# A change to a kernel

A Trainium2 kernel in raw Bass. Each change is traced through the code before it is run; then its result is given, and at the end why.

## The inputs

From the reference program:

~~~python
D_MODEL = 1024
BATCH = 1
SEQ = 256
DEPTH = 2
CHUNK = 64
Q_BLOCK = 128
RMS_EPS = 1e-6
LN_EPS = 1e-5
ROPE_THETA = 500000.0
ROPE_FRACTION = 4
DIFF_HEADS = D_MODEL // 256
DIFF_HEAD_DIM = 64
DIFF_WIDTH = DIFF_HEADS * 2 * DIFF_HEAD_DIM
CONV_CHANNELS = D_MODEL - DIFF_WIDTH
CONV_WIDTH = 31
SSM_CHANNELS = D_MODEL // 4
SSM_GROUP = 16
SSM_GROUPS = SSM_CHANNELS // SSM_GROUP
SSM_STATE = 64
DT_MIN = 1e-3
DT_MAX = 1e-1
MLA_V_DIM = 128
MLA_HEADS = (D_MODEL - SSM_CHANNELS) // MLA_V_DIM
MLA_NOPE_DIM = 128
MLA_ROPE_DIM = 64
MLA_Q_RANK = D_MODEL // 4
MLA_KV_RANK = D_MODEL // 8
MLA_ROPE_THETA = 10000.0
D_FF = -(-8 * D_MODEL // (3 * 256)) * 256
EVEN_IN = 3 * DIFF_WIDTH + 2 * CONV_CHANNELS
ODD_IN = SSM_CHANNELS + MLA_Q_RANK + MLA_KV_RANK + MLA_ROPE_DIM
GRID_W = 64
CTX_LEN = 256
HEAD_DIM = 64
NA_HEADS = 8
NA_WIN_H = 8
NA_WIN_W = 16
GQA_Q_HEADS = 8
GQA_KV_HEADS = 2
GQA_REP = GQA_Q_HEADS // GQA_KV_HEADS
NA_WIDTH = NA_HEADS * HEAD_DIM
EPS = 1e-6
def setup_inputs(seed=0):
    out = dict(first_inputs(seed))
    for name, value in second_inputs(seed + 1).items():
        if name != "x":
            out[name + "_2"] = value
    return out
def setup_inputs(seed=0):
    import zlib
    import numpy as np
    out = dict(_drawn_inputs(seed))
    spreads = {}
    factors = {'l0_mix_post': 2.814,
     'l0_subln': 3.302,
     'l0_conv_ln_g': 3.852,
     'l0_conv_ln_b': 3.678,
     'l0_ffn_pre': 3.1,
     'l0_ffn_post': 4.4,
     'l1_mix_pre': 4.204,
     'l1_mix_post': 5.059,
     'l1_a_re': 8.0,
     'l1_a_im': 2.829,
     'l1_log_dt': 3.027,
     'l1_b_re': 4.218,
     'l1_b_im': 3.778,
     'l1_c_re': 3.853,
     'l1_c_im': 4.103,
     'l1_b_glu': 8.0,
     'l1_q_norm': 8.0,
     'l1_kv_norm': 5.542,
     'l1_ffn_pre': 4.02,
     'l1_ffn_post': 6.093,
     'b_mod_2': 5.56,
     'norm1_2': 8.0,
     'na_rpb_2': 8.0,
     'q_gain_2': 8.0,
     'k_gain_2': 8.0,
     'norm2_2': 5.361,
     'final_norm_2': 2.82}
    for name, (base, spread) in spreads.items():
        noise = np.random.default_rng([zlib.crc32(name.encode()), seed]).standard_normal(out[name].shape)
        drawn = base * np.exp(spread * noise) if base else spread * noise
        out[name] = __import__('jax').numpy.asarray(drawn.astype(out[name].dtype))
    for name, factor in factors.items():
        out[name] = (out[name] * factor).astype(out[name].dtype)
    return out
~~~

## The kernel

This version passes the check below. Parts that the changes do not touch are left out, as marked.

~~~python
from contextlib import ExitStack
import numpy as np
import concourse.bass as bass
from concourse import mybir
F32 = mybir.dt.float32
F32R = mybir.dt.float32r
I32 = mybir.dt.int32
ALU = mybir.AluOpType
ACT = mybir.ActivationFunctionType
AX_X = mybir.AxisListType.X
P = 128
D = 1024
# ... lines 13 to 47 left out
VCOL, NV = columns(VEC)
RCOL, NR = columns(ROW)
CCOL, NC = columns(CON)
# ... lines 51 to 121 left out
class Plan:
# ... lines 123 to 127 left out
    def gemm(self, name, w, widths, at=None, pair=None, halves=1, modulated=(), k_groups=None):
# ... lines 129 to 134 left out
        tiles, col, rows = [], 0, w.shape[0] // P
# ... lines 136 to 160 left out
        for _ in range(n):
# ... lines 162 to 174 left out
def build(nc, a, out):
# ... lines 176 to 223 left out
    EARLY = [*AHEAD, "mix_x1"]
# ... lines 225 to 234 left out
    with ExitStack() as stack:
        def sb(name, shape, dt=F32, st=stack):
            return st.enter_context(nc.sbuf_tensor(name, shape, dt))
        def sem(name):
            return stack.enter_context(nc.semaphore(name))
        ones, avg = sb("ones", [P, P]), sb("avg", [P, P])
        con = sb("con", [P, NC])
        vec = sb("vec", [P, NV])
# ... lines 243 to 346 left out
        bank = [stack.enter_context(nc.psum_tensor(f"bank{i}", [P, 512], F32)) for i in range(8)]
# ... lines 348 to 352 left out
        gub, gub0 = bank[4:6], bank[0:2]
        def C_(name):
            return con[:, CCOL[name][0]:CCOL[name][1]]
        def V_(name, k=None):
            s, e = VCOL[name]
            return vec[:, s:e] if k is None else vec[:, s + k:s + k + 1]
        def R_(name):
            return row[:, RCOL[name][0]:RCOL[name][1]]
        ident = C_("ident")
# ... lines 362 to 383 left out
        lsq, lsd, lrs = scalars(4), scalars(4), scalars(4)
        gsq, gsd, grs = scalars(20), scalars(20), scalars(20)
        nscale, csilu, gcol = scalars(8), scalars(16), scalars(8)
        dt, mag, th, th16, kf, cs, sn, fre, fim, t8a, t8b, den = (scalars(8) for _ in range(12))
        ki = scalars(8).bitcast(I32)
# ... lines 389 to 395 stand in the diff
        const_set = sem("const_set")
        norm_ss, norm_std, norm_xn = sem("norm_ss"), sem("norm_std"), sem("norm_xn")
        norm_tr, norm_xt, xt_split = sem("norm_tr"), sem("norm_xt"), sem("xt_split")
        evac, o_rows, res_half = sem("evac"), sem("o_rows"), sem("res_half")
        y_half, res_ss, res_sum, res_std, res_done = (sem(n) for n in ("y_half", "res_ss", "res_sum", "res_std", "res_done"))
        silu_ready, h_ready, hid_tr, hid_split = sem("silu_ready"), sem("h_ready"), sem("hid_tr"), sem("hid_split")
        dve_step, act_step = sem("dve_step"), sem("act_step")
        c_silu, c_set, disc_a, disc_v, b_bar, b_tr, b_ev = (sem(n) for n in ("c_silu", "c_set", "disc_a", "disc_v", "b_bar", "b_tr", "b_ev"))
        lam_p, lam_e = sem("lam_p"), sem("lam_e")
        mod_row, mod_tr, mod_ready = sem("mod_row"), sem("mod_tr"), sem("mod_ready")
        glu_sig, glu_done, rope_done = sem("glu_sig"), sem("glu_done"), sem("rope_done")
        qk_tr, qk_ev, sc_done, max_done, exp_done, w_done = (sem(n) for n in ("qk_tr", "qk_ev", "sc_done", "max_done", "exp_done", "w_done"))
        wt_tr, wt_ev, pv_done, o_sq, o_std, o_norm, o_tr = (sem(n) for n in ("wt_tr", "wt_ev", "pv_done", "o_sq", "o_std", "o_norm", "o_tr"))
        u_tr, u_ev, conv_y, conv_mean, conv_sq, conv_var, conv_std, conv_xc, conv_z = (
            sem(n) for n in ("u_tr", "u_ev", "conv_y", "conv_mean", "conv_sq", "conv_var", "conv_std", "conv_xc", "conv_z"))
        lat_ss, lat_std, lat_xn, lat_tr, lat_ev = (sem(n) for n in ("lat_ss", "lat_std", "lat_xn", "lat_tr", "lat_ev"))
        ssm_ut, ssm_uev, mla_rope, mla_tr, mla_ev = (sem(n) for n in ("ssm_ut", "ssm_uev", "mla_rope", "mla_tr", "mla_ev"))
        c_neg, uq_ev, bu_done, bu_taken, x_state, y_state, y_skip, z_gelu, z_glu, z_sig = (
            sem(n) for n in ("c_neg", "uq_ev", "bu_done", "bu_taken", "x_state", "y_state", "y_skip", "z_gelu", "z_glu", "z_sig"))
        at_sc, at_max, at_exp, at_p, at_rinv, at_tr, at_ev, at_pv, at_y = (
            sem(n) for n in ("at_sc", "at_max", "at_exp", "at_p", "at_rinv", "at_tr", "at_ev", "at_pv", "at_y"))
        scale_set, bias_set, g_sq, g_std, qkv_ready, qt_tr, qt_ev = (
            sem(n) for n in ("scale_set", "bias_set", "g_sq", "g_std", "qkv_ready", "qt_tr", "qt_ev"))
        gate_sig, m_ready, m_tr, m_ev, diag_set, gate_mm, gate_set, fin_ss, fin_std, fin = (
            sem(n) for n in ("gate_sig", "m_ready", "m_tr", "m_ev", "diag_set", "gate_mm", "gate_set", "fin_ss", "fin_std", "fin"))
        def pair_of(name, i):
            if name in ("in_c0", "in_x0", "in_x1") and i >= PRELUDE:
                return bank[4], bank[5]
            if name in ("uq", "ukv"):
                return bank[2 * ((i + (name == "ukv")) % 2)], bank[2 * ((i + (name == "ukv")) % 2) + 1]
            p = 2 * ((plan.first_pair[name] + i) % 3)
            return bank[p], bank[p + 1]
        def turn_banks(name):
            if name in ("ffn0", "ffn1"):
                return bank[2:6]
            if name in AHEAD or name.startswith("ffn"):
                return bank[4:8]
            if name == "mix_x1":
                return [bank[6], bank[7], *pair_of("in_c1", 1)]
            job = name.replace("mix_", "in_").replace("mix", "in").replace("m_", "o_")
            return [b for b in bank[0:6] if b not in pair_of(job, 0)]
        block = stack.enter_context(nc.Block())
# ... lines 438 to 446 stand in the diff
                elif j >= RING:
                    sp.wait_ge(lo_ready, plan.split(j - RING + 1))
            def load(j):
                w, k, rows, col, width = plan.source[j]
                slot_free(j)
                dst = raw[:, j % RING, 0:rows * width].rearrange("p (k n) -> p k n", k=rows)
                src = w[k * P:(k + rows) * P, col:col + width].rearrange("(k p) n -> p k n", p=P)
                if rows > 1:
                    h = rows // 2
# ... lines 456 to 459 left out
                for d, s in parts:
                    sp.dma_start(d, s).then_inc(raw_loaded[j % RING], 16)
            def load_gu(slot, gate, up, c, col):
                dst = raw[:, slot, :].rearrange("p (k n) -> p k n", k=2)
                for w, at in ((gate, 0), (up, GU_W)):
                    sp.dma_start(dst[:, :, at:at + GU_W],
                                 w[2 * c * P:(2 * c + 2) * P, bass.ds(col, GU_W)].rearrange("(k p) n -> p k n", p=P))\
                      .then_inc(raw_loaded[slot], 16)
            def load_down(slot, down, r):
                for at in (0, D // 2):
                    sp.dma_start(raw[:, slot, at:at + D // 2], down[bass.ds(r, P), at:at + D // 2])\
                      .then_inc(raw_loaded[slot], 16)
            def load_ffn(name, between=None):
# ... lines 473 to 479 left out
                if j0 - 1 in plan.whole:
                    sp.wait_ge(chunk_used, j0)
                with sp.Fori(0, FF_STEPS - 1) as i:
                    for c in range(GU_CH + DN_CH):
                        j = j0 + GU_CH + c
                        sp.wait_ge(lo_ready, i * RING + plan.split(j - RING + 1))
# ... lines 486 to 493 left out
            def load_ctx():
                sp.wait_ge(chunk_used, plan.mod_end[1])
                sp.wait_ge(z_glu, 1)
                sp.wait_ge(xt_split, split_at["out1"] + 1)
                sp.dma_start(C[:, :, :], a["ctx"].rearrange("(t p) d -> p t d", p=P)).then_inc(ctx_in, 16)
            for name in plan.order:
                if name == "in1":
                    sp.wait_ge(res_done, TT)
                    for i, w in enumerate(("c_re", "c_im")):
                        sp.dma_start(cz[i], a[w].rearrange("p (j c) -> p j c", j=SSM_J)).then_inc(c_in, 16)
                if name.startswith("ffn"):
                    load_ffn(name, load_ctx if name == "ffn1" else None)
# ... lines 506 to 511 stand in the diff
            sp.wait_ge(xt_split, n_split)
            sp.dma_start(fgain, a["post"][4:5, :].broadcast_to([P, D])).then_inc(fgain_in, 16)
            for t in range(TT):
                sp.wait_ge(fin, t + 1)
                sp.dma_start(out[t * P:(t + 1) * P, :], Y[:, t, :]).then_inc(out_stored, 16)
            sp.wait_ge(out_stored, 16 * TT)
# ... lines 518 to 520 left out
        def _(pool):
# ... lines 522 to 549 left out
        def _(act):
            at = [0]
            def hi_until(end):
                for j in range(at[0], min(end, plan.count)):
                    if j in plan.whole:
                        continue
                    s = j % RING
                    n = size(j) if j in plan.source else HALF
                    act.wait_ge(raw_loaded[s], 32 * (j // RING + 1))
                    if j >= RING:
                        act.wait_ge(chunk_used, j - RING + 1)
                    nc.scalar.activation(wh[:, s, 0:n], raw[:, s, 0:n], ACT.Copy).then_inc(hi_ready, 1)
                at[0] = max(at[0], end)
            def ahead(job):
                hi_until(plan.end(job) + RING)
# ... lines 565 to 574 left out
            def norm_roots(name, src, ready):
                n = norm_no[name]
                prepare_roots()
                for t in range(TT):
                    ready(t)
# ... lines 580 to 584 left out
                    nc.scalar.activation(std[:, t:t + 1], sumsq[:, t:t + 1], ACT.Sqrt, scale=1.0 / D, bias=eps6)\
                      .then_inc(norm_std, 1)
            def gated_roots(name, src):
# ... lines 588 to 595 left out
                step(nc.scalar.activation(sumsq4[:, 2:4], sumsq4[:, 0:2], ACT.Identity, scale=1.0 / D, bias=eps6))
                hi_until(plan.first[name] + GU_CH + 1)
                settle()
                for t in range(TT):
                    residual_done("o" + name[3:], t)
                    act.wait_ge(norm_ss, TT * n + t)
                    nc.scalar.activation(flat[:, 512:], src[:, t, 512:], ACT.Square, accum_out=sumsq[:, t:t + 1]).then_inc(norm_ss, 1)
# ... lines 603 to 611 stand in the diff
                    for k in (2 * pair, 2 * pair + 1):
# ... lines 613 to 622 stand in the diff
                    if r + t:
                        act.wait_ge(res_ss, r + t)
                    if t == 1:
                        act.wait_ge(y_half, r + 1)
                    nc.scalar.activation(xf[:, 0, :], banks[t][:, :], ACT.Square,
                                         accum_out=sumsq4[:, 2 * n + t:2 * n + t + 1]).then_inc(res_ss, 1)
            def post_roots(name, next_gain):
                r = TT * res_no[name]
                for t in range(TT):
                    act.wait_ge(res_sum, r + t + 1)
                    nc.scalar.activation(std[:, t:t + 1], sumsq[:, t:t + 1], ACT.Sqrt, scale=1.0 / D, bias=eps6)\
# ... lines 634 to 637 left out
            def post_gemm(name, next_gain):
                last = [tile[2][-1][0] for tile in plan.tiles[name]]
                for n in range(2):
                    hi_until(last[n] + RING - 1)
# ... lines 642 to 644 left out
                    post_squares(name, n, pair_of(name, n))
                post_roots(name, next_gain)
            def post_ffn(name, next_gain):
                hi_until(plan.end(name) + RING - 2)
# ... lines 649 to 655 left out
            def ffn(name, sg, pieces=(), ahead=lambda: None):
                f, j0 = FFNS.index(name), plan.first[name]
                hi_until(j0 + RING)
                hi_until(j0 + RING + GU_CH)
# ... lines 660 to 666 left out
                def loop_step(j1, i):
# ... lines 668 to 675 left out
                    silu(gub)
# ... lines 677 to 685 left out
                ahead()
                hi_until(j0 + FF_CH)
                act.wait_ge(chunk_used, j0 + FF_CH - 2 * DN_CH)
                silu(gub)
            def tail(name):
# ... lines 691 to 700 stand in the diff
                hi_until(plan.tiles["in0"][i][2][part][0] + RING)
            def taps(first, last):
                for n in range(first, last):
                    if n >= 32:
                        act.wait_ge(tap_used, n - 31)
                    nc.scalar.activation(diagonal[n % 32], ident, ACT.Identity, scale=V_("dw_w", (2 + n % 2) * CONV_W + n // 2),
# ... lines 707 to 709 left out
            for t, b in enumerate(pair_of("in0", 1)):
# ... lines 711 to 747 left out
            nc.scalar.activation(sin_half, angle, ACT.Sin, scale=0.5).then_inc(disc_a, 1)
# ... lines 749 to 756 left out
            for qb in range(2):
                act.wait_ge(o_sq, qb + 1)
                nc.scalar.activation(osd[:, 4 * qb:4 * qb + 4], osq[:, 4 * qb:4 * qb + 4], ACT.Sqrt, scale=1.0 / (2 * DH),
# ... lines 760 to 764 left out
            hi_until(plan.first["out0"] + 4)
# ... lines 766 to 772 left out
            hi_until(plan.first["out0"] + RING)
            act.wait_ge(conv_xc, 2)
            for c in range(CONV_T):
                nc.scalar.activation(bank[2 + c // 2][:, SEQ * (c % 2):SEQ * (c % 2) + SEQ], yc[:, c, :], ACT.Silu,
                                     scale=V_("ln_g", c), bias=V_("ln_b", c)).then_inc(conv_z, 1)
            post_gemm("out0", 1)
            row_norm("ffn0", X, lambda k: V_("l0_ffn_pre", k), lambda k: zero, lambda t: residual_done("out0", t),
                     lambda: hi_until(plan.first["ffn0"] + 2))
            ffn("ffn0", sg1)
            post_ffn("ffn0", 2)
            row_norm("mix1", X, lambda k: V_("l1_mix_pre", k), lambda k: zero, lambda t: residual_done("ffn0", t),
                     lambda: hi_until(plan.first["in1"] + 2))
            hi_until(plan.tiles["in1"][1][2][0][0] + RING)
# ... lines 786 to 791 left out
            def latent_root(i):
                act.wait_ge(lat_ss, i + 1)
                nc.scalar.activation(lsd[:, 2 * i:2 * i + 2], lsq[:, 2 * i:2 * i + 2], ACT.Sqrt, scale=1.0 / (256, 128)[i],
                                     bias=eps6).then_inc(lat_std, 1)
            def evac_latent(i):
                act.wait_ge(lat_tr, i + 1)
                for k in ((0, 1), (2,))[i]:
                    nc.scalar.activation(xf[:, k // 2, 256 * (k % 2):256 * (k % 2) + 256],
                                         lat_bank[i][:, 256 * (k % 2):256 * (k % 2) + 256], ACT.Identity,
                                         scale=V_("q_norm", k) if k < 2 else V_("kv_norm", 0), bias=zero).then_inc(lat_ev, 1)
# ... lines 802 to 810 left out
            hi_until(plan.tiles["uq"][2][2][0][0] + 1)
            evac_latent(1)
            act.wait_ge(c_in, 32)
            nc.scalar.activation(cz[1], cz[1], ACT.Copy, scale=-1.0).then_inc(c_neg, 1)
            for i in range(3):
                hi_until(plan.tiles["uq"][i][2][0][0] + RING)
                act.wait_ge(chunk_used, plan.tiles["uq"][i][2][-1][0] + 1)
                for t, b in enumerate(pair_of("uq", i)):
                    ins = nc.scalar.activation(q1[:, t, 384 * i:384 * i + 384], b[:, 0:384], ACT.Copy, scale=float(MN + MR) ** -0.5)
# ... lines 820 to 869 left out
            last = [tile[2][-1][0] for tile in plan.tiles["out1"]]
# ... lines 871 to 873 left out
            hi_until(plan.tiles["out1"][1][2][2][0] + 1)
# ... lines 875 to 901 left out
            def evac_in(name, s):
                n = ("c0", "x0", "c1", "x1").index(name)
                act.wait_ge(g_sq, n + 1)
                nc.scalar.activation(gsd, gsq, ACT.Sqrt, scale=1.0 / HD, bias=eps6).then_inc(g_std, 1)
            def half_block(s, l, ahead=lambda: None):
# ... lines 907 to 965 left out
                for pair in range(4):
                    act.wait_ge(m_tr, 4 * n + pair + 1)
                    nc.scalar.activation(xh[:, 2 * pair:2 * pair + 2, :],
                                         turn_banks(f"m_{name}")[pair][:, :].rearrange("p (a b) -> p a b", a=2),
                                         ACT.Copy).then_inc(m_ev, 1)
                tail(f"o_{name}")
                mod_norm(f"ffn_{name}", s, l, 3, None,
                         lambda: hi_until(plan.end(f"o_{name}") + RING))
                if name != "x1":
                    act.wait_ge(xt_split, split_at[f"m_{name}"] + 4)
                ffn(f"ffn_{name}", sg2, [lambda h=h: load_bias(("c0", "x0").index(name), slice(h, h + 2)) for h in range(0, NAH, 2)]
                    if name != "x1" else [], ahead)
                tail(f"ffn_{name}")
# ... lines 979 to 983 left out
            for t in range(TT):
# ... lines 985 to 990 left out
                nc.scalar.activation(std[:, t:t + 1], sumsq[:, t:t + 1], ACT.Sqrt, scale=1.0 / D, bias=eps6).then_inc(fin_std, 1)
        @block.vector
        def _(dve):
# ... lines 994 to 1006 left out
            def norm_rows(name, src):
                n = norm_no[name]
                for t in range(TT):
# ... lines 1010 to 1012 left out
                    to, rows = (early, src) if name in EARLY else (rdiag, ident.unsqueeze(1).broadcast_to([P, TT, P]))
                    v.tensor_scalar(to[:, t, :], rows[:, t, :], rstd[:, t:t + 1], None, ALU.mult).then_inc(norm_xn, 1)
# ... lines 1015 to 1019 left out
            def row_norm(name, src):
                norm_rows(name, src)
                norm_splits(name)
            def tile_done(name, i):
                dve.wait_ge(chunk_used, plan.tiles[name][i][2][-1][0] + 1)
            def take(name, i, put):
                tile_done(name, i)
                width = plan.tiles[name][i][1]
                for t, b in enumerate(pair_of(name, i)):
# ... lines 1029 to 1049 left out
            def post_gemm(name):
                dve.wait_ge(gain_in, 16 * (res_no[name] + 1))
                for n in range(2):
                    tile_done(name, n)
                    post_products(name, n, pair_of(name, n))
# ... lines 1055 to 1063 left out
            def ffn(name, sg, h, meanwhile=None, ahead=None):
# ... lines 1065 to 1076 left out
                if meanwhile:
                    for i in range(FF_STEPS - 1):
                        next(meanwhile, None)
                        hidden(gub, i)
                    return
                with dve.Fori(0, FF_STEPS - 2) as i:
                    hidden(gub, i)
                if ahead:
                    ahead()
                hidden(gub, FF_STEPS - 2)
# ... lines 1087 to 1089 left out
            step(v.memset(eps6, 1e-6))
            step(v.memset(eps5, 1e-5))
            step(v.memset(ones[:, :], 1.0))
            step(v.memset(avg[:, :], 1.0 / CONV_C))
            step(v.memset(cw[:, :, :], 0.0))
# ... lines 1095 to 1101 stand in the diff
                v.tensor_tensor_reduce(R_(q), R_(q), R_(k), 1.0, 0.0, ALU.mult, ALU.add, lamp[:, i:i + 1]).then_inc(lam_p, 1)
            dve.wait_ge(c_silu, 1)
            v.tensor_copy(cw[:, :, 22:24], csilu.rearrange("p (k s) -> p k s", s=2)).then_inc(c_set, 1)
            def reduced(x, turns, count):
                step(v.tensor_scalar(turns, x, float(1 / (2 * np.pi)), None, ALU.mult))
# ... lines 1107 to 1200 left out
            dve.wait_ge(con_in, 16)
            tile_done("in0", 0)
            for t, b in enumerate(pair_of("in0", 0)):
# ... lines 1204 to 1207 left out
            def take_rotated(i, lo, scale):
                tile_done("in0", i)
                banks = pair_of("in0", i)
# ... lines 1211 to 1213 left out
                def scaled(out, x, factor):
                    step(v.scalar_tensor_tensor(out=out, in0=x, scalar=scale, in1=factor, op0=ALU.mult, op1=ALU.mult))
                for t in range(TT):
                    step(v.tensor_scalar(qk[:, t, lo:lo + DW], banks[t][:, :], scale, None, ALU.mult))
# ... lines 1218 to 1329 left out
            def modulation(l):
                rows = xf[:, 1, 0:SEQ]
                dve.wait_ge(chunk_used, plan.mod_end[l])
                dve.wait_ge(xt_split, split_at[f"ffn{l}"] + 4)
                v.tensor_copy(rows, modbank[:, 0:SEQ]).then_inc(mod_row, 1)
# ... lines 1335 to 1501 left out
            def head_norm(name, s, l, first):
# ... lines 1503 to 1505 left out
                rows = gst_c1 if name == "c1" else gst
# ... lines 1507 to 1560 left out
            def half_block(s, l, last_addition=lambda: None, ahead=None):
                name = f"{'cx'[s]}{l}"
                job = f"in_{name}"
# ... lines 1564 to 1572 left out
                rows = gst_c1 if name == "c1" else gst
                norm = head_norm(name, s, l, GQH if name == "c1" else 0)
                for i, what in enumerate(tiles):
# ... lines 1576 to 1596 left out
                    if what == 4:
                        dve.wait_ge(evac, plan.tile_no[job] + i + 1)
# ... lines 1599 to 1637 left out
                def y_split(pair):
                    dve.wait_ge(at_y, y_at[name] + 2 * pair + 2)
                    dve.wait_ge(chunk_used, plan.tiles[job][PRELUDE + 3][2][pair][0] + 1)
# ... lines 1641 to 1709 left out
        def _(pe):
            mm, tr = nc.tensor.matmul, nc.tensor.transpose
# ... lines 1712 to 1720 left out
            def tile_chunk(name, i, part, shift=0, rows_done=None):
                width, parts = plan.tiles[name][i][1:]
                j, k0, rows = parts[part]
# ... lines 1724 to 1736 left out
            def column_tile(name, i, shift=0, x_name=None):
# ... lines 1738 to 1740 left out
                for part, (j, k0, rows) in enumerate(plan.tiles[name][i][2]):
                    if x_name:
                        x_ready(x_name, max((shift + k0 + rows) // 2, 2 if x_name in AHEAD else 1))
                    tile_chunk(name, i, part, shift)
            def gemm(name, shift=0, x_name=None):
                for i in range(len(plan.tiles[name])):
                    if i == 1 and x_name in AHEAD:
                        pe.wait_ge(res_done, TT * (res_no[AHEAD[x_name]] + 1))
                    column_tile(name, i, shift, x_name if i == 0 else None)
            def mod_chunk(j):
                w, k0, rows, col, width = plan.source[j]
# ... lines 1752 to 1754 left out
                for r in range(rows):
                    for half in range(2):
                        k, strip = k0 + r, 32 * (2 * r + half)
                        ins = mm(modbank[strip:strip + 32, 0:SEQ], cw[:, k, c],
                                 raw[:, j % RING, r * width + SEQ * half:r * width + SEQ * half + SEQ],
                                 start=n == 0 and k < 2, stop=n == 11 and k >= KD - 2, skip_group_check=True)
# ... lines 1761 to 1764 left out
            def mod_turn(l):
                pe.wait_ge(mod_row, l + 1)
                for c in range(4):
                    half, b = divmod(c, 2)
                    ins = mm(modbank[:, 24 * c:24 * c + 24], xf[:, 1, P * b:P * b + P], C_("modsum")[:, 24 * half:24 * half + 24],
                             start=True, stop=True, skip_group_check=True)
                ins.then_inc(mod_tr, 1)
            def turn(b, src, done):
                for i in range(2):
                    for t in range(TT):
                        ins = tr(b[:, 256 * i + P * t:256 * i + P * t + P], src(i, t), ident)
                ins.then_inc(done, 1)
            def rows_turn(name, pairs=range(4)):
                n = norm_no[name]
                if name not in EARLY:
                    src = C if name == "ffn_c0" else X
                    for pair, t in ((0, 0), (1, 0), (0, 1), (1, 1), (2, 0), (2, 1), (3, 0), (3, 1)):
                        pe.wait_ge(norm_xn, TT * n + t + 1)
                        for k in (2 * pair, 2 * pair + 1):
                            at = 256 * (k % 2) + P * t
                            ins = mm(turn_banks(name)[pair][:, at:at + P], src[:, t, k * P:k * P + P], rdiag[:, t, :], start=True,
                                     stop=True, skip_group_check=True)
                        if t == 1:
                            ins.then_inc(norm_tr, 1)
                    return
                rows = early
                pe.wait_ge(norm_xn, TT * n + TT)
                for pair in pairs:
                    if name == "mix_x1" and pair == 2:
                        pe.wait_ge(evac, plan.tile_no["in_c1"] + 2)
                    turn(turn_banks(name)[pair], lambda i, t: rows[:, t, (2 * pair + i) * P:(2 * pair + i + 1) * P], norm_tr)
            def ffn(name, h, between=lambda: None, ahead=None):
                f, j0 = FFNS.index(name), plan.first[name]
                def gate_up(j, i=None, step=0, x_name=None, chunks=range(GU_CH)):
                    more = 0 if i is None else i * RING
                    banks = gub if step else gub0
# ... lines 1801 to 1847 left out
                if ahead:
                    rows_turn(ahead, (0, 1))
                down(j0 + FF_CH - DN_CH, step=FF_STEPS - 1, last=True)
            def softmax(name, n_units, scores, p_ring, p_slots, pT, kcs, weighted, per_chunk, fill=lambda u: None):
# ... lines 1852 to 1866 left out
                for u in range(n_units):
# ... lines 1868 to 1871 left out
                    if u >= 2:
                        pe.wait_ge(at_ev, u0 + u - 1)
                    for kc in range(kcs(u)):
                        ins = tr(bank[3 + u % 2][:, kc * P:kc * P + P], p_ring[:, u % p_slots, kc * P:kc * P + P], ident)
                    ins.then_inc(at_tr, 1)
# ... lines 1877 to 1884 stand in the diff
                turn(qk_bank0[b], lambda i, t: qk[:, t, (2 * b + i) * P:(2 * b + i + 1) * P], qk_tr)
            for i in range(5):
                if i >= 3:
                    pe.wait_ge(evac, plan.tile_no["in0"] + i - 2)
                for part, (j, k0, rows) in enumerate(plan.tiles["in0"][i][2]):
                    if i == 0:
                        x_ready("mix0", (k0 + rows) // 2)
# ... lines 1892 to 1911 left out
            for qb in range(2):
                n, per = ((P, 4), (SEQ, 2))[qb]
                for h in range(DHEADS):
                    for half in range(2):
                        i, c = h + DHEADS * half, slice(64 * half, 64 * half + 64)
                        b = bank[(4 if qb == 0 else 0) + i // per][:, (i % per) * n:(i % per) * n + n]
                        ins = mm(b, qkT[c, h, qb * P:qb * P + P], qkT[c, DHEADS + h, 0:n], start=True, stop=True,
                                 skip_group_check=True)
                ins.then_inc(sc_done, 1)
            def conv(first, last):
                for n in range(first, last):
                    w, c = divmod(n, 2)
                    pe.wait_ge(tap_set, n + 1)
                    ins = mm(scratch[:, SEQ * c:SEQ * c + SEQ], diagonal[n % 32], uT[:, 2 + c, w:w + SEQ], start=n == 0,
                             stop=w == CONV_W - 1, skip_group_check=True)
# ... lines 1927 to 1931 left out
            for h in range(DHEADS):
                ins = tr(bank[4][:, h * P:h * P + P], s0[:, 2 * h, :], ident)
# ... lines 1934 to 1937 left out
            for i in range(2 * DHEADS):
                ins = tr(bank[i // 4][:, (i % 4) * P:(i % 4) * P + P], s1[:, 2 * (i // 2), (i % 2) * P:(i % 2) * P + P], ident)
# ... lines 1940 to 1942 left out
            for qb in range(2):
                pe.wait_ge(wt_ev, (1, 3)[qb])
                for h in range(DHEADS):
                    for kc in range(qb + 1):
                        w = w0T[:, h, :] if qb == 0 else w1T[:, 2 * h + kc, :]
                        ins = mm(bank[2 + qb][:, h * P:h * P + P], w, v0[:, kc, h * P:h * P + P], start=kc == 0,
                                 stop=kc == qb, skip_group_check=True)
# ... lines 1950 to 1956 left out
            def normalised(at, src, done):
                for c in range(CONV_T):
                    ins = mm(scratch[:, at:at + SEQ], avg[:, :], src[:, SEQ * c:SEQ * c + SEQ], start=c == 0, stop=c == CONV_T - 1,
                             skip_group_check=True)
# ... lines 1961 to 1964 left out
            x_ready("out0", 2)
            tile_chunk("out0", 0, 0)
            tile_chunk("out0", 0, 1)
            pe.wait_ge(conv_sq, 1)
            normalised(SEQ, s1.rearrange("p a b -> p (a b)"), conv_var)
            tile_chunk("out0", 1, 0)
            tile_chunk("out0", 1, 1)
            for i in range(2):
                for part in (2, 3):
# ... lines 1974 to 1983 stand in the diff
            def drive(j):
                if j >= 2:
                    pe.wait_ge(bu_taken, j - 1)
                for i in range(2):
                    ins = mm(drive_bank[j % 2][:, SEQ * i:SEQ * i + SEQ], bt[i][:, j, :], uT1[:, j // 4, :], start=True, stop=True,
                             skip_group_check=True)
                ins.then_inc(bu_done, 1)
            def state(j):
                pe.wait_ge(x_state, 3 * j + 3)
                y = state_bank[:, SEQ * (j // 4):SEQ * (j // 4) + SEQ]
                for i in range(2):
                    for n, z in enumerate((z_cos, z_sin)):
                        x = z[:, SEQ * (i if n == 0 else i):SEQ * (i if n == 0 else i) + SEQ]
                        ins = mm(y, cz[i][:, j, :], x, start=j == 0 and i == 0 and n == 0, stop=j % 4 == 3 and i == 1 and n == 1,
                                 skip_group_check=True)
# ... lines 1999 to 2006 left out
            def latent_turn(i):
                pe.wait_ge(lat_xn, TT * (i + 1))
                for k in ((0, 1), (2,))[i]:
                    for t in range(TT):
                        ins = tr(lat_bank[i][:, 256 * (k % 2) + P * t:256 * (k % 2) + P * t + P],
                                 proj[:, t, 256 + k * P:256 + k * P + P], ident)
# ... lines 2013 to 2021 left out
            def latent_chunk(name, i, shift=0):
                tile_chunk(name, i, 0, shift)
# ... lines 2024 to 2033 left out
            for i in range(3):
                pe.wait_ge(evac, plan.tile_no["ukv"] + i - 1)
                latent_chunk("ukv", i, shift=2)
# ... lines 2037 to 2063 left out
            def mla_scores(u):
# ... lines 2065 to 2069 left out
                mm(b[:, 0:n], qnT[:, h, q], knT[:, h, 0:n], start=True, stop=False, skip_group_check=True)
                mm(b[:, 0:n], qrT[r, h // 2, q], krT[r, 0:n], start=False, stop=True, skip_group_check=True).then_inc(at_sc, 1)
            def mla_values(h):
# ... lines 2073 to 2076 left out
                mm(mla_out[:, 0:SEQ], v1[:, 0, e], w[:, 0, :], start=True, stop=False, skip_group_check=True)
                mm(mla_out[:, P:SEQ], v1[:, 1, e], w[:, 1, P:], start=False, stop=True, skip_group_check=True).then_inc(at_pv, 1)
# ... lines 2079 to 2083 left out
            for u in range(2 * MH):
# ... lines 2085 to 2088 left out
                for kc in range(1 + u % 2):
                    ins = tr(bank[u % 3][:, kc * P:kc * P + P], p1[:, u % 3, kc * P:kc * P + P], ident)
# ... lines 2091 to 2100 left out
            for part in range(3):
                pe.wait_ge(at_y, (2 * part + 2, MH)[part == 2])
                tile_chunk("out1", 0, part)
                mod_chunk(plan.tiles["out1"][0][2][part][0] + 1)
            pe.wait_ge(z_gelu, 1)
            pe.wait_ge(glu_in, 16)
            for o in range(SSM_T):
                for k in range(SSM_T):
                    ins = mm(scratch[:, SEQ * o:SEQ * o + SEQ], wglu[:, k, o * P:o * P + P], zv[:, SEQ * k:SEQ * k + SEQ],
                             start=k == 0, stop=k == SSM_T - 1, skip_group_check=True)
            ins.then_inc(z_glu, 1)
            for part in range(3):
                tile_chunk("out1", 1, part)
            x_ready("out1", 1)
            tile_chunk("out1", 0, 3)
# ... lines 2116 to 2121 stand in the diff
                n = gate_no[name]
                pe.wait_ge(diag_set, n + 1)
                if n % 2:
                    pe.wait_ge(gate_set, 2 * n)
                d = diag.rearrange("p a b -> p (a b)")
                for i, b in enumerate((scratch, modbank)):
                    ins = mm(b[:, :], ones[:, :], d[:, 512 * i:512 * i + 512], start=True, stop=True, skip_group_check=True)
                ins.then_inc(gate_mm, 1)
            def half_block(s, l, context_turns=None):
                name = f"{'cx'[s]}{l}"
                rows_turn(f"mix_{name}", (2, 3))
# ... lines 2133 to 2146 left out
                if name == "c1":
# ... lines 2148 to 2154 left out
                    rows_turn("mix_x1", (0, 1))
# ... lines 2156 to 2171 left out
                def scores(i):
# ... lines 2173 to 2185 left out
                    for n, k in enumerate(sets):
                        for e in range(2):
# ... lines 2188 to 2190 left out
                            ins = mm(unit_bank(2 * i + e)[:, SEQ * n:SEQ * n + SEQ], lhs, rhs, start=n == 0, stop=True,
                                     skip_group_check=True)
                            if n == len(sets) - 1:
                                ins.then_inc(at_sc, 1)
                def weights_turn(i):
                    for e in range(2):
                        u = 2 * i + e
                        pe.wait_ge(at_exp, u0 + u + 1)
                        for kc in range(n_keys // P):
                            ins = tr(unit_bank(u)[:, kc * P:kc * P + P], p_slots[u % 4][:, kc * P:kc * P + P], ident)
                        ins.then_inc(at_tr, 1)
                def values(c):
# ... lines 2203 to 2207 left out
                    for qb in range(2):
                        tr(bank[6][:, SEQ + qb * P:SEQ + qb * P + P], rspread[:, c % 2, qb * P:qb * P + P], ident)
                    for n, k in enumerate(sets):
                        for t in range(TT):
                            kc = TT * n + t
                            for e in range(2):
                                h = 2 * (c % (NAH // 2)) + e
                                x = vv[k][:, t, HD * h:HD * h + HD] if near else gv[k][:, t, HD * (h // 4):HD * (h // 4) + HD]
                                ins = mm(bank[6][64 * e:64 * e + 64, 0:SEQ], x, pT2[:, e, kc, :],
                                         start=kc == 0, stop=kc == n_keys // P - 1, skip_group_check=True)
# ... lines 2218 to 2245 left out
                gemm(f"pb_{name}", shift=4, x_name=f"y_{name}")
                n = ("c0", "x0", "x1").index(name)
                def m_turns(half):
                    pe.wait_ge(m_ready, TT * (2 * n + half + 1))
                    for pair in (2 * half, 2 * half + 1):
                        turn(turn_banks(f"m_{name}")[pair], lambda i, t: m2[:, t, (2 * pair + i) * P:(2 * pair + i + 1) * P], m_tr)
# ... lines 2252 to 2256 left out
                    tile_chunk(f"o_{name}", 0, part)
                    if part == 0:
                        m_turns(1)
                gate_rows(f"ffn_{name}")
                pe.wait_ge(evac, plan.tile_no[f"o_{name}"] - 1)
# ... lines 2262 to 2267 stand in the diff
            half_block(XS, 0)
            half_block(XS, 1, half_block(CTX, 1))
def kernel(**inputs):
    import concourse.bacc as bacc
    from concourse.bass_utils import run_bass_kernel_spmd
# ... lines 2273 to 2280 left out
~~~

## The check

Each version is built for the chip and then run in the instruction-level simulator with its race detector on. The run must end, and the outputs must be finite and agree with the reference within bounds. A version can fail by a data race, a semaphore race, a deadlock, NaN or inf, wrong values, a read of memory that it has not written, or a refusal by the build. The simulator fills memory that was never written with NaN and refuses most reads of bytes that still belong to an earlier tile.

## Change 1, to the kernel above

~~~diff
--- before.py
+++ after.py
@@ -389,7 +389,7 @@
         fgain = arena[:, 0:D]
         con_in, vec_in, row_in, b_in, c_in, glu_in = (sem(n) for n in ("con_in", "vec_in", "row_in", "b_in", "c_in", "glu_in"))
         x_in, ctx_in, gain_in, fgain_in, bias_in = (sem(n) for n in ("x_in", "ctx_in", "gain_in", "fgain_in", "bias_in"))
-        out_stored, x_in1 = sem("out_stored"), sem("x_in1")
+        out_stored, x_in1, ident_in = sem("out_stored"), sem("x_in1"), sem("ident_in")
         tap_set, tap_used, tap_out = sem("tap_set"), sem("tap_used"), sem("tap_out")
         raw_loaded = [sem(f"raw_loaded{i}") for i in range(RING)]
         hi_ready, lo_ready, chunk_used = sem("hi_ready"), sem("lo_ready"), sem("chunk_used")
@@ -438,9 +438,8 @@
         @block.sync
         def _(sp):
             sp.dma_start(X[:, 0, :], a["x"][0:P, :]).then_inc(x_in, 16)
+            sp.dma_start(con[:, 0:P], a["consts"][:, 0:P]).then_inc(ident_in, 16)
             sp.dma_start(X[:, 1, :], a["x"][P:SEQ, :]).then_inc(x_in1, 16)
-            sp.dma_start(vec[:, :], a["vecs"]).then_inc(vec_in, 16)
-            sp.dma_start(con[:, :], a["consts"]).then_inc(con_in, 16)
             def slot_free(j):
                 if j >= RING and j - RING in plan.whole:
                     sp.wait_ge(chunk_used, j - RING + 1)
@@ -506,6 +505,10 @@
                 else:
                     for j in range(plan.first[name], plan.end(name)):
                         load(j)
+                        if j == 0:
+                            sp.dma_start(vec[:, :], a["vecs"]).then_inc(vec_in, 16)
+                        if j == 1:
+                            sp.dma_start(con[:, P:], a["consts"][:, P:]).then_inc(con_in, 16)
                         if j == 2:
                             sp.dma_start(row[:, :], a["rows"].broadcast_to([P, NR])).then_inc(row_in, 16)
                             sp.dma_start(gain[:, :], a["post"][0:1, :].broadcast_to([P, D])).then_inc(gain_in, 16)
@@ -603,9 +606,11 @@
                     act.wait_ge(norm_ss, TT * n + t + 1)
                     nc.scalar.activation(std[:, t:t + 1], sumsq[:, t:t + 1], ACT.Sqrt, scale=1.0 / D, bias=sumsq4[:, 2 + t:3 + t])\
                       .then_inc(norm_std, 1)
-            def norm_turned(name, scale, shift):
+            def norm_turned(name, scale, shift, halfway=lambda: None):
                 n, banks = norm_no[name], turn_banks(name)
                 for pair in range(KD // 2):
+                    if pair == 2:
+                        halfway()
                     act.wait_ge(norm_tr, 4 * n + pair + 1)
                     if pair >= 2:
                         act.wait_ge(xt_split, split_at[name] + pair - 1)
@@ -613,10 +618,10 @@
                         c = 256 * (k % 2)
                         nc.scalar.activation(xf[:, pair % 2, c:c + 256], banks[pair][:, c:c + 256], ACT.Identity,
                                              scale=scale(k), bias=shift(k)).then_inc(norm_xt, 1)
-            def row_norm(name, src, scale, shift, ready, meanwhile=lambda: None):
+            def row_norm(name, src, scale, shift, ready, meanwhile=lambda: None, halfway=lambda: None):
                 norm_roots(name, src, ready)
                 meanwhile()
-                norm_turned(name, scale, shift)
+                norm_turned(name, scale, shift, halfway)
             def post_squares(name, n, banks):
                 r = 4 * res_no[name] + 2 * n
                 for t in range(TT):
@@ -691,10 +696,10 @@
                 hi_until(plan.end(name) + RING - 2)
             act.wait_ge(const_set, 1)
             def inputs_ready():
-                hi_until(2)
+                hi_until(1)
                 act.wait_ge(vec_in, 16)
             row_norm("mix0", X, lambda k: V_("l0_mix_pre", k), lambda k: zero,
-                     lambda t: act.wait_ge((x_in, x_in1)[t], 16), inputs_ready)
+                     lambda t: act.wait_ge((x_in, x_in1)[t], 16), inputs_ready, lambda: hi_until(2))
             nc.scalar.activation(csilu, V_("c"), ACT.Silu).then_inc(c_silu, 1)
             act.wait_ge(con_in, 16)
             def in0_until(i, part):
@@ -1095,7 +1100,7 @@
             step(v.memset(uT[:, :, 0:PAD], 0.0))
             settle()
             v.engine_nop().then_inc(const_set, 1)
-            dve.wait_ge(con_in, 16)
+            dve.wait_ge(ident_in, 16)
             row_norm("mix0", X)
             dve.wait_ge(row_in, 16)
             for i, (q, k) in enumerate((("lq1", "lk1"), ("lq2", "lk2"))):
@@ -1877,8 +1882,16 @@
                     if u >= 3 and u % 2:
                         value(u // 2 - 1)
                 value(n_units // 2 - 1)
+            def resting(job):
+                return [b for b in bank[0:6] if b not in (*pair_of(job, 0), *pair_of(job, 1))][0]
+            def keep_pace(b, n, rows=ident):
+                for _ in range(n):
+                    mm(b[:, 0:P], rows, ones[:, :], start=True, stop=True, skip_group_check=True)
+            pe.wait_ge(const_set, 1)
+            keep_pace(turn_banks("mix0")[0], 16, ones[:, :])
+            pe.wait_ge(ident_in, 16)
+            rows_turn("mix0")
             pe.wait_ge(con_in, 16)
-            rows_turn("mix0")
             def u_turn(b):
                 turn(scratch, lambda i, t: u0[:, t, (2 * b + i) * P:(2 * b + i + 1) * P], u_tr)
             def qk_turn0(b):
@@ -1974,10 +1987,12 @@
                     x_ready("out0", part + 1)
                     tile_chunk("out0", i, part)
             modulate("mod0_norm")
+            keep_pace(resting("out0"), 14)
             rows_turn("ffn0")
             ffn("ffn0", h1, lambda: mod_turn(0))
             pe.wait_ge(mod_ready, 4)
             modulate("mod1_in")
+            keep_pace(gub[0], 16)
             rows_turn("mix1")
             def b_turn(b):
                 turn(b_bank[b], lambda i, t: bbar[i][:, 2 * b + t, :], b_tr)
@@ -2116,6 +2131,7 @@
             mod_chunk(plan.tiles["out1"][0][2][3][0] + 1)
             tile_chunk("out1", 1, 3)
             modulate("mod1_norm")
+            keep_pace(resting("out1"), 12)
             rows_turn("ffn1")
             ffn("ffn1", h1, lambda: mod_turn(1), "mix_c0")
             def gate_rows(name):
@@ -2262,6 +2278,7 @@
                 for part in range(4):
                     tile_chunk(f"o_{name}", 1, part, rows_done=o_rows if part == 3 else None)
                 pe.wait_ge(gate_set, 2 * gate_no[f"ffn_{name}"] + 2)
+                keep_pace(turn_banks(f"ffn_{name}")[0], 11)
                 rows_turn(f"ffn_{name}")
                 ffn(f"ffn_{name}", h2, ahead={"c0": "mix_x0", "x0": "mix_c1"}.get(name))
             half_block(CTX, 0)
~~~

### Trace

1. The diff in order.
 - `ident_in` is added to the semaphores.
 - SP: `con[:, 0:P]` is loaded alone on `ident_in`. `vecs` moves behind `load(0)` and `con[:, P:]` behind `load(1)`, on their old semaphores.
 - ACT: `norm_turned` and `row_norm` gain `halfway`. `inputs_ready` uses `hi_until(1)`, and `hi_until(2)` moves before pair 2 of `mix0`.
 - DVE: the wait before `mix0` becomes `ident_in`.
 - PE: `resting` and `keep_pace` are added. `keep_pace` writes columns 0:128 of one bank. It is called before the turns of `mix0`, `ffn0`, `mix1`, `ffn1` and each `ffn_` half block. The `con_in` wait moves behind `rows_turn("mix0")`.

2. The split constant load. The writes to `con` cover columns 0..127 and 128..NC-1, so they are disjoint. `ident = C_("ident")` must be the first entry of `CON`; that table is left out, but the new name `ident_in` with width P agrees with a [128,128] identity there. DVE waits `ident_in` >= 16 before forming `rdiag` from `ident`. PE waits the same before its first turn with it. Both are one DMA on one semaphore, and the Trainium skill on DMA says the full 16 means all data landed.

3. Does ACT read `ident` in `taps` with only `con_in` behind it? ACT first finishes `norm_turned("mix0")`, which waits `norm_tr` up to 4. PE increments that only after its own `ident_in` wait. The identity is therefore ordered before `taps` through PE, and the other columns by the kept `act.wait_ge(con_in, 16)`.

4. Does DVE read other columns of `con` early? The lambda products use `R_`, which is behind `row_in`. The code retains `dve.wait_ge(con_in, 16)` before `tile_done("in0", 0)`. The discretisation lines between them are left out, so a read of `con` there cannot be excluded from print. The retained wait stands just where constants for the rotary tables would first be used. GpSimd's waits are left out as well.

5. Moved `vecs`. ACT reads `V_("l0_mix_pre", k)` after `vec_in` >= 16. DVE's printed use of `csilu` follows `c_silu`, from ACT after that wait. `load(0)`, `load(1)` and `load(2)` meet no slot wait because j < RING, so SP reaches both constant loads without help from any engine. No cycle starts there.

6. `halfway`. `hi_until(1)` converts chunk 0 and sets at[0]=1. After pairs 0 and 1, `hi_until(2)` needs `raw_loaded[1]` >= 32 only, then converts chunk 1. Chunk order and the `hi_ready` count stay 1, 2. Pair 2 waits `norm_tr` >= 3, then `xt_split` for the xf slot. Could the split of pair 0 wait on chunk 1? The first x split needs `norm_xt`, which ACT has already supplied; chunk 1 needs only its DMA. The other callers get an empty lambda.

7. `keep_pace` before `mix0`. PE waits `const_set` >= 1. DVE sets it after `ones` is filled and `settle()`. The banks are those not in `pair_of("in0", 0)`, and nothing has used PSUM yet. Each of the 16 matmuls has K=128, M=128, N=128, fp32, 512 bytes of one bank, `start=True`. The real turn also starts with `start=True` and overwrites the columns. The Trainium skill on PSUM says PE's writes land in issue order, so the overwrite is ordered on the same engine.

8. `keep_pace(resting("out0"), 14)`. The in0 job has 5 tiles, so a continuing rotation gives `out0` pair 2, then pair 0: banks 4,5 and 0,1. Resting is then bank 2. In any case `resting` excludes both pairs that DVE and ACT may still be reading. Who last read bank 2? `conv_z` places ACT output in banks 2 and 3 for the x of `out0`. PE has waited `x_ready("out0", 4)` for part 3, hence every split of that x is complete, and those reads with it.

9. `keep_pace(gub[0], 16)` writes bank 4 after `ffn0`. Readers of bank 4 are `silu(gub)` and `hidden(gub, ...)`. The last `down` call needs hidden rows built from them, and PE has issued that `down`, so both readers are past. The final sums must lie outside `gub`, because they accumulate through the steps that refill `gub`. `post_ffn` may still read those sums, yet bank 4 is not among them.

10. `keep_pace(resting("out1"), 12)`. The same exclusion of both pairs applies. The attention and state results that used the lower banks feed x of `out1`, consumed by chunks 0 to 3 of both tiles. `modbank` and `scratch` are not in `bank[0:6]` if they are the two remaining banks; their definition is left out, but `turn_banks` keeps `ffn0` on 2..5 with modulation live, consistent with this.

11. `keep_pace(turn_banks(f"ffn_{name}")[0], 11)` writes bank 4. `rows_turn` wrote bank 4 too, but behind `norm_xn`, which follows the residual's reads of the o_ banks. The new write has only `gate_set` >= 2n+2, which covers the gate rows in scratch and modbank. Could bank 4 hold an o_ tile? `pair_of` gives p = 2*((first_pair + i) % 3) for i = 0, 1. With first_pair 0 the tiles are in 0..3 and bank 4 is free; with 1 or 2 bank 4 holds a tile still being read. The `first_pair` assignment and the `pair=` arguments are left out.

12. What the printed lines say about that value: `evac >= tile_no[o]-1` before o_ tile 1 fits tile 1 reusing the pair of pb_ tile 0, whichever the start. That does not fix the start. The call differs from the `resting` form used for out0 and out1, which leaves this place either tuned to a known layout or exposed.

13. `gate_set`'s producer does not appear, so it is not shown whether it orders any o_ read. If bank 4 were occupied, the failure would be an unordered PE write against a VectorE or ScalarE read, a race, in all three half blocks.

14. Everything else closes. The riskiest access is the bank 4 write of step 11; no printed line shows a conflict and the first_pair layout that would settle it is left out. The forecast leans to a pass, with a race as the main alternative.

Verdict before the run: it passes the check (chance of passing: 66 in 100).

### Result

The version passed the check.

## Why change 1 passed

A near version failed with a data race:

~~~text
PsumBankConflict: PSUM bank conflict (core 0): PE WRITE(bank4) and the earlier Activation READ(bank4) both use PSUM bank 4, partitions 0-31, and nothing orders them: the earlier instruction is Activation instruction #149 and engine PE is only synchronized with Activation instructions through #148.
Prior Instruction I-2647 : ACT Activation wait:S[chunk_used]>=70 out=[dt.float32@xf_set:[[1024, 128], [1, 512]], dt.float32@small_set+9:[[400, 128], [1, 1]]] in=[dt.float32@bank4_set:[[512, 128], [1, 512]], 0, 1, 0] func=ActivationFunctionType.Square  update:S[res_ss]++1
[cut]
~~~

From that version to this one:

~~~diff
--- before.py
+++ after.py
@@ -1883,4 +1883,6 @@
                         value(u // 2 - 1)
                 value(n_units // 2 - 1)
+            def resting(job):
+                return [b for b in bank[0:6] if b not in (*pair_of(job, 0), *pair_of(job, 1))][0]
             def keep_pace(b, n, rows=ident):
                 for _ in range(n):
@@ -1986,5 +1988,5 @@
                     tile_chunk("out0", i, part)
             modulate("mod0_norm")
-            keep_pace(bank[4], 14)
+            keep_pace(resting("out0"), 14)
             rows_turn("ffn0")
             ffn("ffn0", h1, lambda: mod_turn(0))
@@ -2130,5 +2132,5 @@
             tile_chunk("out1", 1, 3)
             modulate("mod1_norm")
-            keep_pace(bank[4], 12)
+            keep_pace(resting("out1"), 12)
             rows_turn("ffn1")
             ffn("ffn1", h1, lambda: mod_turn(1), "mix_c0")
~~~

The easiest place to break was the added PE writes just before `rows_turn`, while ScalarE and VectorE may still read the output tiles for the residual. `modulate(...)` comes first in program order, but no printed wait there covers those readers. The choice of bank is therefore the protection: `resting(job)` takes a bank of `bank[0:6]` outside both `pair_of(job, 0)` and `pair_of(job, 1)`.

The near version wrote `bank[4]` at the `out0` and `out1` calls. The message names a PE write of bank4 against an Activation `Square` that reads bank4 and increments `res_ss`. That is the form of the instruction in `post_squares`, which reads `pair_of(name, n)`. PE was synchronized with Activation only through #148, and the read was #149. The two calls are the only use sites that differ. The `out0` call is likely the one reported, since it comes first; the message does not name the PE instruction.

The later turns reach bank 4 too, but behind `pe.wait_ge(norm_xn, TT * n + t + 1)`, likely after those squares.

The PSUM page gives the rule: two engines must be kept apart by bank and quadrant, whatever the columns. The message enforces the same rule.

On a chip. No chip run of this version is shown, and a pass in the simulator leaves that open.

The trace in hindsight. Step 8 decided it: `resting` excludes both pairs, and part 3 waits `x_ready("out0", 4)`. Its banks 4,5 and 0,1 were inferred from an unprinted start; the near message, if it concerns `out0`, agrees that bank 4 held a tile. Step 10 applies the same exclusion to `out1`.

Steps 4, 9, 11 and 13 rested on left-out lines: reads of `con` on VectorE and GpSimd, the banks of the `down` sums, `first_pair`, and the producer of `gate_set`. The pass settles, for the simulator, that no unordered access was found there, including bank 4 at the half blocks. It does not show whether the layout or `gate_set` protects that bank.

To carry over. When filler matmuls are added ahead of a wait that guarded the next PSUM writes, list the banks of every output tile that ScalarE or VectorE may still read, and check that the filler's bank is in none of them or is ordered behind those reads.
